# A change to a kernel

A Trainium2 kernel in raw Bass. Each change is traced through the code before it is run; then its result is given, and at the end why.

## The inputs

From the reference program:

~~~python
D_MODEL = 1024
BATCH = 1
SEQ = 256
DEPTH = 2
CTX_LEN = 256
GRID_W = 64
N_HEADS = 16
HEAD_DIM = D_MODEL // N_HEADS
D_FF = 2816
N_MIXERS = 2
NA_KH_MAX = 8
NA_KW = 16
NA_QC = 16
NA_KBW = 2 * NA_KW
CONV_W = 3
ROPE_BASE = 10000.0
N_MOD = 9
N_NA_LAYERS = (DEPTH + N_MIXERS - 1) // N_MIXERS
N_CONV_LAYERS = DEPTH // N_MIXERS
DN_ALPHA = (2.0 * DEPTH) ** 0.25
DN_BETA = (8.0 * DEPTH) ** -0.25
LN_EPS = 1e-6
N_META = 16
CHUNK = 128
PAD = CHUNK
ROPE_THETA = 10000.0
EPS = 1e-6
LB_FLOOR = 1e-30
RET_HEADS = 4
RET_DK = 128
RET_DV = 256
HG_HEADS = 8
HG_DK = 128
HG_DV = 128
DA_HEADS = 8
DA_DH = 64
DA_DV = 2 * DA_DH
N_BRANCH = 3
BRANCH_WIDTH = 1024
Q_BLOCK = 128
MASK_VALUE = -1e30
RET_QK_W = RET_HEADS * RET_DK
RET_V_W = RET_HEADS * RET_DV
HG_K_W = HG_HEADS * HG_DK
HG_V_W = HG_HEADS * HG_DV
DA_QK_W = DA_HEADS * 2 * DA_DH
DA_V_W = DA_HEADS * DA_DV
IN_WIDTH = sum(IN_SPLITS)
F32 = jnp.float32
_drawn_inputs = setup_inputs
def setup_inputs(seed=0):
    out = dict(first_inputs(seed))
    for name, value in second_inputs(seed + 1).items():
        if name != "x":
            out[name + "_2"] = value
    return out
def setup_inputs(seed=0):
    import zlib
    import numpy as np
    out = dict(_drawn_inputs(seed))
    spreads = {}
    factors = {'na_rpb': 26.951,
     'hg_lb_2': 13.119,
     'da_subln_g_2': 4.827,
     'norm_ffn_g_2': 2.842,
     'ffn_conv_b_2': 5.51,
     'norm_final_g_2': 8.114}
    for name, (base, spread) in spreads.items():
        noise = np.random.default_rng([zlib.crc32(name.encode()), seed]).standard_normal(out[name].shape)
        drawn = base * np.exp(spread * noise) if base else spread * noise
        out[name] = jnp.asarray(drawn.astype(out[name].dtype))
    for name, factor in factors.items():
        out[name] = (out[name] * factor).astype(out[name].dtype)
    return out
~~~

## The kernel

This version passes the check below. Parts that the changes do not touch are left out, as marked.

~~~python
from contextlib import ExitStack
import math
import numpy as np
import concourse.bass as bass
from concourse import mybir
F32 = mybir.dt.float32
F32R = mybir.dt.float32r
I32 = mybir.dt.int32
ALU = mybir.AluOpType
ACT = mybir.ActivationFunctionType
AX = mybir.AxisListType
P = 128
D = 1024
KT = D // P
F = 2816
FT = F // P
SEQ = 256
CTX = 256
N_META = 16
T1 = SEQ + CTX
T2 = N_META + SEQ
DEPTH = 2
PW = 512
UW = 256
NSLOT = 4
SHALLOW = ((0, 4), (4, 4))
DEEP = ((0, 4), (4, 4), (8, 4), (12, 4), (16, 3), (19, 3))
ADA = DEPTH * 9 * D // PW
ADA_FIRST = 4
NH, HD = 16, 64
GRID_W, GRID_H = 64, SEQ // 64
RH = 4
HH = 8
# ... lines 34 to 37 left out
TURN = 4
CHUNKS = ((0, 128), (128, 128), (256, 16))
LEVELS = (1, 2, 4, 8, 16, 32, 64)
NEG = -1e30
COLS = {}
_at = 0
for _name, _n in (("c", 2 * KT), ("ada_b", DEPTH * 9 * KT), ("ln_g", DEPTH * 3 * KT), ("ln_b", DEPTH * 3 * KT),
                  ("mix_g", DEPTH * KT), ("ffn_g", DEPTH * KT), ("final_g", KT), ("sc_w", 3 * KT),
                  ("conv_w", DEPTH * 3 * 2 * FT), ("conv_b", DEPTH * 2 * FT), ("hg_lb", DEPTH * KT),
                  ("subln", DEPTH), ("lam", DEPTH * 4)):
# ... lines 48 to 55 stand in the diff
def rotation(half, width):
    r = np.zeros((P, P), np.float32)
    for base in range(0, P, width):
# ... lines 59 to 62 left out
def first_constants():
    out = np.zeros((P, NC1), np.float32)
    out[:, 0:128] = np.eye(P)
    out[:, C1["rot"]:C1["rot"] + P] = rotation(HD // 4, HD // 2)
    t = np.arange(SEQ)
    inv = 10000.0 ** (-np.arange(HD // 4) / (HD // 4))
    for p in range(P):
# ... lines 70 to 72 left out
        out[p, C1["cos"]:C1["cos"] + SEQ] = np.cos(ang)
        out[p, C1["sin"]:C1["sin"] + SEQ] = np.sin(ang)
    for p in range(P):
# ... lines 76 to 82 stand in the diff
    out[:, 0:P] = rotation(64, 128)
    out[:, P:2 * P] = rotation(32, 64)
    pos = np.arange(T2, dtype=np.float32)
    for key, dim in (("_r", 128), ("_d", 64)):
        inv = (np.float32(10000.0) ** (-np.arange(0, dim, 2, dtype=np.float32) / np.float32(dim))).astype(np.float32)
        ang = inv[np.arange(P) % (dim // 2)][:, None] * pos[None, :]
        out[:, C2["cos" + key]:C2["cos" + key] + T2] = np.cos(ang)
        out[:, C2["sin" + key]:C2["sin" + key] + T2] = np.sin(ang)
# ... lines 91 to 96 left out
    reset[[t0 for t0, _ in CHUNKS]] = 0.0
# ... lines 98 to 106 left out
def gemm_steps(w):
    steps = []
    def add(name, units, src, layer=0, t0=0, T=SEQ, kch=SHALLOW, unroll=False):
        steps.append(dict(name=name, units=units, src=src, layer=layer, t0=t0, T=T, kch=kch, unroll=unroll))
    def plain(ap, col0=0):
        v = ap.rearrange("(k p) n -> p k n", p=P)
        def src(u, k0, nk):
# ... lines 114 to 117 left out
    def paired(ap, first, second):
        v = ap.rearrange("(k p) n -> p k n", p=P)
        def src(u, k0, nk):
# ... lines 121 to 144 left out
    for layer in range(DEPTH):
        w_in = w["w_in_2"][layer]
        for n, kinds in enumerate(((("store", 8, 0, 0), ("gate", 4, 2048, 16)),
# ... lines 148 to 150 left out
            for kind, units, at, tile in kinds:
                add(kind, units, plain(w_in, at), layer, T=T2)
                steps[-1]["tile"] = tile
                steps[-1]["after_rms"] = at == 0
            steps[-1]["mixer"] = n
            add("mgate", 4, plain(w_in, 10240 + n * D), layer, T=T2)
            add("branch", 4, plain(w["w_branch_2"][layer, n]), layer, T=T2)
            steps[-1]["n"] = n
        add("add", 4, plain(w["w_out_2"][layer]), layer, T=T2)
        steps[-1]["rms"] = ("ffn_g", layer)
        add("conv", FT, paired(w["w_ffn_in_2"][layer], 0, F), layer, T=T2)
# ... lines 162 to 175 stand in the diff
def ada_mix(s):
    Q = s["Q0"]
    for u in range(s["units"]):
        yield "unit", u, Q
        Q += 2
        for n in ada_after(u):
            yield "panel", n, Q
            Q += 4
RPB_W = 128
def two_block_kernel(nc, w, tokens, meta, cols_d, const1_d, const2_d, rpb_d, rpb_skew, out_d):
    steps, n_chunks = gemm_steps(w)
    ctx = ExitStack()
    with ctx:
# ... lines 189 to 195 left out
            def take(self, name, shape, dt=F32):
                off = (self.at + 31) // 32 * 32
                size = 4 * int(np.prod(shape[1:]))
                self.at = off + size
                assert self.at <= arena, (name, self.at, arena)
                return nc.alloc_sbuf_tensor_at(name, shape, dt, offset=off)
        R = Region(base)
        raw = R.take("raw", [P, NSLOT, 4, UW])
        high = R.take("high", [P, NSLOT, 4, UW], F32R)
        low = R.take("low", [P, NSLOT, 4, UW], F32R)
        x_at = R.at
        X = R.take("X", [P, KT, T1])
        cols = R.take("cols", [P, NCOL])
        con1 = R.take("con1", [P, NC1])
# ... lines 210 to 212 left out
        RS = R.take("RS", [P, 2, T1])
        epsc = R.take("epsc", [P, 2])
        dst = R.take("dst", [P, 4, 4])
# ... lines 216 to 221 left out
        GL = A.take("GL", [P, FT, T1], F32R)
        A2 = Region(inner)
        TC = A2.take("TC", [P, KT, T1])
# ... lines 225 to 232 stand in the diff
        scf = A3.take("scf", [P, 4 * 2 * KT])
        adarow = RS[:, 0, :]
        A4 = Region(inner)
        NQ = A4.take("NQ", [P, KT, SEQ])
        NK = A4.take("NK", [P, KT, T1])
# ... lines 238 to 251 left out
        H = B.take("H", [P, KT, T2])
# ... lines 253 to 257 left out
        Y = B.take("Y", [P, KT, T2])
# ... lines 259 to 266 left out
        MI = B.take("MI", [P, 24, T2])
        MJ = B.take("MJ", [P, 8, T2])
        MG = B.take("MG", [P, 8, T2])
        assert B.at <= arena - 4 * NC2 - 96
        QB = Region(oh_at).take("QB", [P, KT, T2])
        QB1 = Region(x_at).take("QB1", [P, KT, T2])
        DEC = Region(x_at).take("DEC", [P, 3 * RH, T2])
        EX = Region(sx_at).take("EX", [P, KT, T2])
# ... lines 275 to 282 left out
        PS = ctx.enter_context(nc.psum_tensor("PS", [P, 8, PW], F32))
# ... lines 284 to 288 left out
        s_raw = [sem(f"raw_slot{q}_loaded") for q in range(NSLOT)]
        s_raw0 = [sem(f"raw_first_panel{n}_loaded") for n in range(ADA_FIRST)]
        s_high = sem("high_chunks")
        s_low = sem("low_chunks")
        s_chunk = sem("chunks_multiplied")
# ... lines 294 to 302 left out
        s_silu = sem("silu_c_steps")
        s_sc4 = sem("silu_c_ready")
# ... lines 305 to 319 left out
        for s in steps:
            s["act0"], s["mid0"], s["hid0"], s["gb0"] = act, mid, hid, gb
            act += ACTS.get(s["name"], 0) * s["units"]
            mid += MIDS.get(s["name"], 0) * s["units"]
            hid += HIDS.get(s["name"], 0) * s["units"]
            gb += (1 if s["name"] == "conv" else 0) * s["units"]
        def rolled(s):
            return s["units"] > 4 and not s["unroll"]
        def slot_of(s, p, c):
            return (len(s["kch"]) * p + c) % NSLOT
# ... lines 330 to 338 stand in the diff
                    for Q, slot, nk in ahead(s, i, p):
                        split(Q, slot, nk)
                    if first and not p and between:
# ... lines 342 to 344 left out
            if rolled(s):
                with eng.Fori(1, s["units"] // 2) as i:
                    two(i)
# ... lines 348 to 357 stand in the diff
            return ap.rearrange("p a t -> p (a t)")
        def bc(ap, n):
            return bass.AP(ap.tensor, ap.offset, [ap.ap[0], [0, n], *ap.ap[1:]])
        def sm(name, c=0):
            names = ("ag", "ag_", "gate", "gate_", "xg", "xb", "ab", "ab_", "lbm0", "lbm1", "olb0", "olb1",
                     "sub", "lam", "t0", "t1", "t2", "t3")
            at = names.index(name + "_" * c) * KT
            return small[:, at:at + KT]
        def smcol(name, n, c=0, w=1):
            names = ("ag", "ag_", "gate", "gate_", "xg", "xb", "ab", "ab_", "lbm0", "lbm1", "olb0", "olb1",
                     "sub", "lam", "t0", "t1", "t2", "t3")
            return small[:, bass.ds(names.index(name + "_" * c) * KT + n, w)]
        SUM_BANK, VAR_BANK, COL_BANK = 4, 5, 6
# ... lines 371 to 451 left out
        ident = con1[:, 0:P]
# ... lines 453 to 482 left out
        def tail_act_high(act, n, hh, h):
            ne = 2 if n == 0 else 1
            act.wait_ge(s_ot, hh + 1)
            nc.scalar.copy(OH[:, h * ne:(h + 1) * ne, :], SY[:, hh % 2, 0:ne, :]).then_inc(s_oth, 1)
# ... lines 487 to 500 left out
        def tail_dve_low(dve, n, hh, h):
# ... lines 502 to 505 left out
            nc.vector.tensor_tensor(OL[:, t, :], sy, OH[:, t, :].bitcast(F32), ALU.subtract).then_inc(s_tail_low, 1)
# ... lines 507 to 517 left out
        def rope_pe(pe, rot, first, n):
            for u in range(n):
                if first + u >= 2:
                    pe.wait_ge(s_rope1, first + u - 1)
                nc.tensor.matmul(PS[:, 6 + u % 2, 0:T2], rot, MI[:, u, :], start=True, stop=True).then_inc(s_rot, 1)
        def rope_dve(dve, sin, first, n):
            for u in range(n):
                dve.wait_ge(s_rot, first + u + 1)
                if u >= 2:
                    dve.wait_ge(s_rope2, first + u - 1)
# ... lines 528 to 532 left out
        def rope_add(dve, first, u):
            dve.wait_ge(s_rope1, first + u + 1)
            dve.wait_ge(s_ropec, first + u + 1)
            nc.vector.tensor_tensor(MI[:, u, :], MI[:, u, :], SX[:, u % 2, 0, :], ALU.add).then_inc(s_rope2, 1)
        def rope_pool(pool, cos, first, n):
            for u in range(n):
                pool.wait_ge(s_rot, first + u + 1)
                nc.gpsimd.tensor_tensor(MI[:, u, :], MI[:, u, :], cos, ALU.mult).then_inc(s_ropec, 1)
# ... lines 541 to 697 left out
        def da_dve(dve, link, layer):
# ... lines 699 to 708 left out
            for t in range(DU + 11):
# ... lines 710 to 723 left out
                if 1 <= t <= DU:
# ... lines 725 to 737 left out
                    nc.vector.tensor_reduce(dst[0:wd, u % 4, 0:2], s, AX.X, ALU.max, negate=True).then_inc(s_dx, 1)
# ... lines 739 to 743 left out
        Q_, CBT, K_ = MI[:, 0:8, :], MI[:, 8:16, :], MI[:, 16:24, :]
# ... lines 745 to 856 left out
        def hg_act(act, layer):
# ... lines 858 to 871 left out
            for u in range(HH // 2 + 2):
# ... lines 873 to 878 left out
                if u >= 2:
                    v = u - 2
                    act.wait_ge(s_ot, u0 + v + 1)
                    nc.scalar.copy(OH[:, 2 * v:2 * v + 2, :], SY[:, v % 2, :, :]).then_inc(s_oth, 1)
# ... lines 883 to 896 left out
        def left_exponents(pool, layer, n):
# ... lines 898 to 903 left out
            left, _, _ = halves((EX, MJ)[n % 2][:], LEVELS[n])
            cl, _, ref = halves(CBT, LEVELS[n])
            nc.gpsimd.tensor_tensor(left, ref, cl, ALU.subtract).then_inc(s_hp, 1)
# ... lines 907 to 944 left out
        def right_exponents(dve, layer, n):
# ... lines 946 to 951 left out
            _, er, _ = halves((EX, MJ)[n % 2][:], LEVELS[n])
            _, cr, ref = halves(CBT, LEVELS[n])
            nc.vector.tensor_tensor(er, cr, ref, ALU.subtract).then_inc(s_hr, 1)
        def level_operands(dve, layer, n):
            s = LEVELS[n]
            el, er, _ = halves((EX, MJ)[n % 2][:], s)
            kl, _, _ = halves(K_, s)
            _, qr, _ = halves(Q_, s)
            bl, br, _ = halves((QB, QB1)[n % 2][:], s)
# ... lines 961 to 965 left out
        def hg_dve(dve, link, layer):
            t, d, a, p = HT * layer, HDV * layer, HAC * layer, HPO * layer
            def pick(n):
# ... lines 969 to 974 left out
                for c, (t0, wd) in enumerate(CHUNKS):
                    mask = con2[0:wd, m:m + wd].bitcast(I32)
                    if n:
# ... lines 978 to 980 left out
                        src = PS[0:wd, level_bank(n - 1) + c, 0:HH * wd // 2]
# ... lines 982 to 992 left out
            def end_exponents():
# ... lines 994 to 997 left out
                nc.vector.tensor_tensor(e2, ref, c2, ALU.subtract).then_inc(s_hd, 1)
# ... lines 999 to 1022 left out
            for u in range(HH // 2 + 1):
# ... lines 1024 to 1030 left out
                if u:
                    v = u - 1
                    dve.wait_ge(s_oth, u0 + v + 1)
                    nc.vector.tensor_tensor(OL[:, 2 * v:2 * v + 2, :], SY[:, v % 2, :, :],
                                            OH[:, 2 * v:2 * v + 2, :].bitcast(F32),
                                            ALU.subtract).then_inc(s_tail_low, 1)
        NU = 4 * KT
        def na_pe(pe, U_end):
# ... lines 1039 to 1046 left out
            for u in range(2 * KT):
                if u >= 2:
                    pe.wait_ge(s_nr1, u - 1)
                src = NQ if u < KT else NK
                nc.tensor.matmul(PS[:, 6 + u % 2, 0:SEQ], con1[:, C1["rot"]:C1["rot"] + P], src[:, u % KT, 0:SEQ],
                                 start=True, stop=True).then_inc(s_nrot, 1)
# ... lines 1053 to 1082 left out
        def na_act(act):
# ... lines 1084 to 1090 left out
            for t in range(NU + 8):
                if 5 <= t < NU + 5:
# ... lines 1093 to 1096 left out
                    nc.scalar.copy(PT[:, u % 2, :], PS[:, 2 + u % 2, :]).then_inc(s_nc, 1)
# ... lines 1098 to 1102 left out
                if t >= 7 and (t - 7) % 4 == 3:
                    hp = (t - 7) // 4
                    act.wait_ge(s_no, 4 * hp + 4)
                    nc.scalar.copy(XH[:, hp, 0:SEQ], PS[:, 6 + hp % 2, 0:SEQ]).then_inc(s_no_high, 1)
        def na_dve(dve, link):
# ... lines 1108 to 1110 left out
            nc.vector.tensor_tensor(sm("t2"), a1, sm("t0"), ALU.subtract).then_inc(s_lb, 1)
            dve.wait_ge(s_bias, 16 * 12)
            colmask = con1[:, C1["colmask"]:C1["colmask"] + GRID_W]
            nc.vector.tensor_tensor(TB[:].rearrange("p h j c -> p (h j) c"), TB[:].rearrange("p h j c -> p (h j) c"),
                                    bc(colmask, 6 * NH), ALU.add)
            sin = con1[:, C1["sin"]:C1["sin"] + SEQ]
            for u in range(2 * KT):
                x = (NQ if u < KT else NK)[:, u % KT, 0:SEQ]
                dve.wait_ge(s_nrot, u + 1)
                nc.vector.tensor_tensor(ROT[:, u % 2, :], PS[:, 6 + u % 2, 0:SEQ], sin, ALU.mult).then_inc(s_nr1, 1)
# ... lines 1121 to 1143 left out
        def na_low(dve, hp):
            dve.wait_ge(s_no_high, hp + 1)
            nc.vector.tensor_tensor(XL[:, hp, 0:SEQ], PS[:, 6 + hp % 2, 0:SEQ], XH[:, hp, 0:SEQ].bitcast(F32),
                                    ALU.subtract).then_inc(s_no_low, 1)
        def na_pool(pool):
            for u in range(2 * KT):
                x = (NQ if u < KT else NK)[:, u % KT, 0:SEQ]
                pool.wait_ge(s_nrot, u + 1)
                nc.gpsimd.tensor_tensor(x, x, con1[:, C1["cos"]:C1["cos"] + SEQ], ALU.mult).then_inc(s_nrc, 1)
# ... lines 1153 to 1168 left out
        def rms_act(act, m):
# ... lines 1170 to 1174 left out
            if m < 4:
                for k in range(0, KT, 2):
                    act.wait_ge(s_rmod, KT * m + k + 2)
                    nc.scalar.copy(NHh[:, k:k + 2, :], TN[:, k:k + 2, :]).then_inc(s_rxh, 1)
        def rms_dve(dve, m, name, layer):
# ... lines 1180 to 1184 left out
            if m < 4:
                for hf in range(2):
                    k = slice(4 * hf, 4 * hf + 4)
                    dve.wait_ge(s_rxh, 4 * m + 2 * hf + 2)
                    nc.vector.tensor_tensor(NHl[:, k, :], TN[:, k, :], NHh[:, k, :].bitcast(F32),
                                            ALU.subtract).then_inc(s_rxl, 1)
        block = ctx.enter_context(nc.Block())
        @block.sync
        def _(sp):
            def ada_src(n, c):
                layer, i = divmod(n, ADA // DEPTH)
                v = w["ada_w"][layer].rearrange("(k p) n -> p k n", p=P)
                return [v[:, 2 * c + x, PW * i:PW * i + PW] for x in range(2)]
            def load(dst, loaded, parts):
                for src, ks, ns in parts:
                    sp.dma_start(dst[:, ks, ns], src).then_inc(loaded, 16)
            def load_ada(dst, loaded, n, c):
# ... lines 1202 to 1214 stand in the diff
                    load_ada(raw0[:, 4 * n + c], s_raw0[n], n, c)
            for s in steps:
                if s.get("with_ada"):
# ... lines 1218 to 1228 stand in the diff
                        for p in range(2):
                            load_unit(s, i, p)
                else:
                    for i in range(s["units"] // 2):
                        for p in range(2):
                            load_unit(s, i, p)
            sp.wait_ge(s_modd_final, KT)
            sp.dma_start(out_d, TN[:, :, N_META:T2]).then_inc(s_out, 16)
            sp.wait_ge(s_out, 16)
        @block.tensor
        def _(pe):
            for _ in range(4):
                pe.sem_inc(s_chunk, 1)
# ... lines 1242 to 1270 stand in the diff
            ada_columns(0)
            for s in steps:
                name, T, t0 = s["name"], s["T"], s["t0"]
# ... lines 1274 to 1279 left out
                elif name == "res":
                    mh, ml = (XH, XL) if (s["layer"] == 0 and s["r"] == 1) else (GH, GL)
                elif name in ("store", "gate", "forget", "mgate", "conv"):
                    mh, ml = NHh, NHl
                elif name == "branch":
                    mh, ml = OH, OL
                elif name == "add":
                    mh, ml = (NHh, NHl) if len(s["kch"]) == 2 else (G2H, G2L)
                def rows_ready(u, c, k_end):
# ... lines 1289 to 1294 left out
                    if len(s["kch"]) > 2:
                        pe.wait_ge(s_hl, s["hid0"] + 2 - FT + k_end)
                    if name == "add" and len(s["kch"]) == 2:
# ... lines 1298 to 1307 stand in the diff
                        slot = (slot0 + c) % NSLOT
                        for j in range(2):
                            out = bank(p, j)[:, :, 0:T].rearrange("p a n -> p (a n)")
                            for k in range(nk):
                                wh = high[:, slot, k, j * P:(j + 1) * P]
                                wl = low[:, slot, k, j * P:(j + 1) * P]
                                xh, xl = mh[:, k0 + k, t0:t0 + T], ml[:, k0 + k, t0:t0 + T]
                                nc.tensor.matmul(out, wh, xh, start=(k0 + k == 0), stop=False)
                                nc.tensor.matmul(out, wh, xl, start=False, stop=False)
                                last = nc.tensor.matmul(out, wl, xh, start=False,
                                                        stop=(c == len(kch) - 1 and k == nk - 1))
                        last.then_inc(s_chunk, 1)
                def sum_pair(v):
                    pe.wait_ge(s_free, s["U0"] + v + 3)
                    return ones_pair(SUM_BANK, X, T, v)
                U_end, nch = s["U0"] + s["units"], len(s["kch"])
                if s.get("with_ada"):
# ... lines 1325 to 1331 stand in the diff
                        else:
                            ada_panel(n, Q)
                            if n % TURN == TURN - 1:
                                due = n // TURN
                    ada_columns(due)
# ... lines 1337 to 1348 stand in the diff
                            rms_pe_pair(pe, rmss, u - 1)
                if s.get("norm"):
# ... lines 1351 to 1366 left out
                    (ret_pe, hg_pe, da_pe)[s["mixer"]](pe, s["layer"], U_end)
                    pe.wait_ge(s_ot, tail_count(s["layer"], s["mixer"]))
# ... lines 1369 to 1379 stand in the diff
                    T = T1 if m < 2 else SEQ
                    nc.scalar.copy(XH[:, k:k + 2, 0:T], TQ[:, k:k + 2, 0:T]).then_inc(s_xh, 1)
            def residual_rows(m, T):
                for k in range(KT):
                    dst = X[:, k, 0:T] if m < 5 else H[:, k, N_META:T2]
                    nc.scalar.activation(dst, TC[:, k, 0:T], ACT.Identity, bias=sm("xb")[:, k:k + 1],
                                         scale=sm("xg")[:, k:k + 1]).then_inc(s_res, 1)
            rows_due = None
# ... lines 1388 to 1400 stand in the diff
                def epilogue(u, p):
                    U = s["U0"] + u
                    done = s["Q0"] + len(s["kch"]) * (u + 1) + 4
                    if name == "glu":
                        act.wait_ge(s_hl, s["hid0"] + u + 1)
                        act.wait_ge(s_chunk, done)
                        nc.scalar.activation(SG[:, p:p + 1, 0:T], bank(p, 0)[:, :, 0:T],
                                             ACT.Sigmoid).then_inc(s_act, 1)
                        act.wait_ge(s_free, U + 3)
                        nc.scalar.copy(GH[:, bass.ds(u, 1), 0:T], SG[:, p:p + 1, 0:T]).then_inc(s_hh, 1)
                    elif name == "cgate":
                        act.wait_ge(s_chunk, done)
                        act.wait_ge(s_free, U + 1)
                        nc.scalar.copy(SG[:, p:p + 1, 0:T], bank(p, 0)[:, :, 0:T]).then_inc(s_act, 1)
                    elif name == "bgate":
                        act.wait_ge(s_free, U + 3)
                        nc.scalar.copy(GH[:, bass.ds(2 * u, 2), 0:T],
                                       SG[:, p, :].rearrange("p (a t) -> p a t", a=2)).then_inc(s_hh, 1)
                    elif name in ("gate", "mgate"):
                        act.wait_ge(s_chunk, done)
                        nc.scalar.activation(gate_room(s, 2 * u), bank(p, 0, 2)[:, :, 0:T],
                                             ACT.Sigmoid).then_inc(s_act, 1)
                    elif name == "forget":
                        act.wait_ge(s_chunk, done)
# ... lines 1425 to 1428 left out
                    elif name == "conv":
                        act.wait_ge(s_chunk, done)
                        for j in range(2):
                            ft = FT * j + u
                            nc.scalar.activation(CB[:, 2 * p + j:2 * p + j + 1, :], bank(p, j)[:, :, 0:T], ACT.Identity,
                                                 bias=col("conv_b", s["layer"] * 2 * FT + ft),
                                                 scale=col("conv_w", (3 * s["layer"] + 2) * 2 * FT + ft)
                                                 ).then_inc(s_act, 1)
                        act.wait_ge(s_free, U + 3)
# ... lines 1438 to 1440 left out
                        nc.scalar.copy(G2H[:, bass.ds(u, 1), :], SG2[:, 2 + p:3 + p, :]).then_inc(s_hh, 1)
                    elif name == "add":
                        rms_act_pair(act, rmss, u, s["U0"] + 4)
# ... lines 1444 to 1446 left out
                if rows_due is not None:
# ... lines 1448 to 1453 left out
                if name == "store" and s["tile"] == 24:
                    def between():
# ... lines 1456 to 1463 stand in the diff
                            nc.scalar.activation(SG[:, n % 2, :], bank(n % 2, 0)[:, 0, :], ACT.Sigmoid).then_inc(s_act, 1)
                            act.wait_ge(s_free, s["U0"] + n + 3)
                            nc.scalar.copy(GH[:, n, :], SG[:, n % 2, :]).then_inc(s_hh, 1)
                else:
                    behind(act, s, split_high, epilogue, between)
                if name == "gate" and s["tile"] == 32:
                    level_exps(act, s["layer"], 0)
                if s.get("norm"):
                    m = norms
                    for q in range(4):
                        k = slice(2 * q, 2 * q + 2)
# ... lines 1475 to 1477 left out
                    nc.scalar.activation(RS[:, 0, 0:T], PS[:, VAR_BANK, 0:T], ACT.Ln, bias=epsc[:, 0:1],
# ... lines 1479 to 1504 left out
                if name == "branch" and s["n"] == 2:
                    for hf in range(2):
                        k = slice(4 * hf, 4 * hf + 4)
                        act.wait_ge(s_yadd, 8 * s["layer"] + 2 * hf + 6)
                        nc.scalar.copy(NHh[:, k, :], Y[:, k, :]).then_inc(s_yh, 1)
        @block.vector
        def _(dve):
            chain = [0]
            def link(ins):
                chain[0] += 1
                ins.then_inc(s_chain, 1)
                dve.wait_ge(s_chain, chain[0])
            norms = rmss = 0
            for _ in range(4):
# ... lines 1519 to 1529 stand in the diff
                return [mod[:, c, at + x * KT:at + (x + 1) * KT] for x in range(3)]
            def columns(m):
                layer, r = divmod(m, 3)
                ng = (layer * 3 + r - 1) if m else None
                for c in range(2 if m < 2 else 1):
                    shift, scale, _ = vectors(m, c)
# ... lines 1536 to 1546 left out
            def modulate(m, src, T, before=None):
# ... lines 1548 to 1556 left out
                def x_low(hf):
                    k = slice(4 * hf, 4 * hf + 4)
                    dve.wait_ge(s_xh, 4 * m + 2 * hf + 2)
                    nc.vector.tensor_tensor(XL[:, k, 0:T], TQ[:, k, 0:T], XH[:, k, 0:T].bitcast(F32),
                                            ALU.subtract).then_inc(s_xl, 1)
# ... lines 1562 to 1569 left out
            def ada_rows(t):
                dve.wait_ge(s_chunk, ada_chunk(TURN * t + TURN - 1) + 8)
                if t:
                    dve.wait_ge(s_adacols, t)
                nc.vector.tensor_copy(adarow, PS[:, SUM_BANK + t % 2, :]).then_inc(s_adarow, 1)
            def ada_chunk(n):
# ... lines 1576 to 1605 stand in the diff
            columns(0)
            dve.wait_ge(s_tokens, 48)
            modulate(0, X, T1)
            for s in steps:
# ... lines 1610 to 1612 left out
                def epilogue(u, p):
                    U = s["U0"] + u
                    done = s["Q0"] + len(s["kch"]) * (u + 1) + 4
                    if name == "glu":
                        glu_hidden(u, p)
                    elif name == "res":
                        dve.wait_ge(s_chunk, done)
# ... lines 1620 to 1629 left out
                    elif name in ("q", "k", "v"):
                        dve.wait_ge(s_chunk, done)
# ... lines 1632 to 1637 left out
                    elif name == "cgate":
# ... lines 1639 to 1642 left out
                        dve.wait_ge(s_free, U + 3)
# ... lines 1644 to 1653 left out
                    elif name == "bgate":
                        dve.wait_ge(s_chunk, done)
# ... lines 1656 to 1659 left out
                    elif name == "store":
                        dve.wait_ge(s_chunk, done)
                        dst = MJ[:, bass.ds(2 * u, 2), :] if s["tile"] == 24 else MI[:, bass.ds(s["tile"] + 2 * u, 2), :]
                        nc.vector.tensor_copy(dst, bank(p, 0, 2)[:, :, 0:T]).then_inc(s_free, 1)
# ... lines 1664 to 1667 left out
                    elif name in ("forget", "mgate"):
                        n = 2 if name == "forget" else 1
                        dve.wait_ge(s_act, s["act0"] + n * (u + 1))
                        dve.wait_ge(s_free, U + 2)
# ... lines 1672 to 1674 left out
                    elif name == "branch":
                        dve.wait_ge(s_chunk, done)
                        f = bass.ds(2 * u, 2)
                        ps = bank(p, 0, 2)[:, :, 0:T]
                        dst = Y if s["n"] == 0 else MG
                        nc.vector.tensor_tensor(dst[:, f, :], MG[:, f, :], ps, ALU.mult).then_inc(s_free, 1)
                        if s["n"]:
                            dve.wait_ge(s_free, U + 3)
                            nc.vector.tensor_tensor(Y[:, f, :], Y[:, f, :], MG[:, f, :], ALU.add).then_inc(s_yadd, 1)
                    elif name == "add":
                        dve.wait_ge(s_chunk, done)
# ... lines 1686 to 1719 left out
                    def between():
                        hg_cumulate(dve, link, s["layer"])
                        right_exponents(dve, s["layer"], 0)
# ... lines 1723 to 1730 stand in the diff
                                ada_modulation(due)
                                due = None
                        elif n % TURN == TURN - 1:
                            due = n // TURN
                            ada_rows(due)
                    ada_modulation(due)
                    dve.wait_ge(s_mod, ADA // TURN)
                    gates(0)
                else:
                    behind(dve, s, split_low, epilogue, between)
# ... lines 1741 to 1776 left out
                if name == "branch" and s["n"] == 2:
                    for hf in range(2):
                        k = slice(4 * hf, 4 * hf + 4)
                        dve.wait_ge(s_yh, 2 * s["layer"] + hf + 1)
                        nc.vector.tensor_tensor(NHl[:, k, :], Y[:, k, :], NHh[:, k, :].bitcast(F32),
                                                ALU.subtract).then_inc(s_yl, 1)
        @block.gpsimd
        def _(pool):
            pool.sem_inc(s_hl, 1)
            pool.sem_inc(s_hl, 1)
            pool.dma_start(cols[:], cols_d).then_inc(s_tokens, 16)
            pool.wait_ge(s_tokens, 16)
            pool.dma_start(con1[:], const1_d).then_inc(s_tokens, 16)
# ... lines 1790 to 1796 left out
            def hidden_low(s, u, p):
# ... lines 1798 to 1809 left out
                nc.gpsimd.tensor_tensor(out, x, h.bitcast(F32), ALU.subtract).then_inc(s_hl, 1)
            for s in steps:
# ... lines 1812 to 1820 left out
                if s["name"] == "res" and s["layer"] == 0 and s["r"] == 0:
# ... lines 1822 to 1824 left out
                    for j in range(6):
                        pool.wait_ge(s_free, U_end + 3 + j)
                        for rp in range(2):
                            src = bass.AP(rpb_skew.tensor, (1 - rp + j) * RPB_W + GRID_W - 1,
                                          [[NH * 7 * RPB_W - 1, GRID_W], [7 * RPB_W, NH], [1, GRID_W]])
                            pool.dma_start(TB[64 * rp:64 * rp + 64, :, j, :], src).then_inc(s_bias, 16)
# ... lines 1831 to 1846 left out
def kernel(**inputs):
# ... lines 1848 to 1856 left out
    cols = np.concatenate([
# ... lines 1858 to 1876 left out
~~~

## The check

Each version is built for the chip and then run in the instruction-level simulator with its race detector on. The run must end, and the outputs must be finite and agree with the reference within bounds. A version can fail by a data race, a semaphore race, a deadlock, NaN or inf, wrong values, a read of memory that it has not written, or a refusal by the build. The simulator fills memory that was never written with NaN and refuses most reads of bytes that still belong to an earlier tile. The race detector takes semaphore waits and drains, with what follows from them, as order. Queue order serves between TensorE's matmuls and transposes, except in the row-tile case below; on another engine it does not order a compute instruction's write after an earlier compute instruction's read, whatever the distance. It also counts as data races, when nothing orders them, two engines on one PSUM bank and 32-partition quadrant, reads included; two matmuls from different row tiles of one tiling mode into one bank and quadrant; and two Pool instructions in which different Q7 cores both read or both write the same 16 partitions, the cores being counted from each operand's start partition. A wait on an engine's compute instruction covers its earlier compute instructions. Most reads of SBUF or PSUM bytes last written under another tensor's name are refused, padding included.

## Change 1, to the kernel above

~~~diff
--- before.py
+++ after.py
@@ -48,8 +48,8 @@
     COLS[_name] = _at
     _at += _n
 NCOL = _at
-C1 = {"ident": 0, "rot": 128, "cos": 256, "sin": 512, "colmask": 768}
-NC1 = 832
+C1 = {"ident": 0, "rot": 128, "cos": 256, "sin": 512, "colmask": 768, "fold": 832}
+NC1 = 840
 C2 = {"rot_r": 0, "rot_d": 128, "cos_r": 256, "sin_r": 528, "cos_d": 800, "sin_d": 1072,
       "gap": 1344, "dmask": 2160, "reset": 2976, "levels": 3248}
 NC2 = 3248 + 8 * 128
@@ -76,7 +76,9 @@
         start = min(max(p % GRID_W - 8, 0), GRID_W - 16)
         row = np.full(GRID_W, NEG, np.float32)
         row[start:start + 16] = 0.0
-        out[p, C1["colmask"]:] = row
+        out[p, C1["colmask"]:C1["fold"]] = row
+        if p % 32 < 2 * TURN:
+            out[p, C1["fold"] + p % 32] = 1.0
     return out
 def second_constants():
     out = np.zeros((P, NC2), np.float32)
@@ -162,14 +164,15 @@
         steps[-1]["after_rms"] = True
         add("add", 4, plain(w["w_ffn_out_2"][layer]), layer, T=T2, kch=DEEP)
         steps[-1]["rms"] = ("mix_g", layer + 1) if layer + 1 < DEPTH else ("final_g", 0)
-    U, Q = 0, 4 * ADA_FIRST
+    U, Q, S = 0, 4 * ADA_FIRST, 0
     for s in steps:
-        s["U0"], s["Q0"] = U, Q
+        s["U0"], s["Q0"], s["S0"] = U, Q, S
         U += s["units"]
         Q += s["units"] * len(s["kch"])
+        S += s["units"] * len(s["kch"])
         if s.get("with_ada"):
             Q += 4 * (ADA - ADA_FIRST)
-    return steps, Q
+    return steps, S
 def ada_after(u):
     n = ADA - ADA_FIRST
     return range(ADA_FIRST + u * n // FT, ADA_FIRST + (u + 1) * n // FT)
@@ -225,8 +228,8 @@
         TQ = A2.take("TQ", [P, KT, T1])
         E1 = Region(A.at)
         SG = E1.take("SG", [P, 2, T1])
-        SC0 = 4 * (TURN - 1)
-        SC4 = E1.take("SC4", [P, KT, SC0 + P], F32R)
+        SC0 = 2 * (TURN - 1)
+        SCW = E1.take("SCW", [P, KT, SC0 + 32])
         e1_end = E1.at
         A3 = Region(inner)
         raw0 = A3.take("raw0", [P, 4 * ADA_FIRST, 4, UW])
@@ -330,9 +333,9 @@
         def ahead(s, i, p):
             nch = len(s["kch"])
             for c in range(nch):
-                Q = s["Q0"] + 2 * nch * i + nch * p + c + 3
-                if not isinstance(Q, int) or Q < n_chunks:
-                    yield Q, slot_of(s, p, c + 3), s["kch"][c + 3][1] if c + 3 < nch else 4
+                S = s["S0"] + 2 * nch * i + nch * p + c + 3
+                if not isinstance(S, int) or S < n_chunks:
+                    yield S, slot_of(s, p, c + 3), s["kch"][c + 3][1] if c + 3 < nch else 4
         def behind(eng, s, split, epilogue, between=None):
             def two(i, first=False):
                 for p in range(2):
@@ -348,10 +351,8 @@
             else:
                 for i in range(1, s["units"] // 2):
                     two(i)
-        def raw_of(Q, slot):
-            if isinstance(Q, int) and Q < 4 * ADA_FIRST:
-                return raw0[:, Q], s_raw0[Q // 4], 128
-            return raw[:, slot], s_raw[slot], 8 * (Q - slot) - 96
+        def mix_chunks(s):
+            return [Q + c for kind, _, Q in ada_mix(s) if kind == "unit" for c in range(2)]
         def col(name, n=0, w=1):
             return cols[:, bass.ds(COLS[name] + n, w)]
         def flat(ap):
@@ -1202,13 +1203,20 @@
                 for x, src in enumerate(ada_src(n, c)):
                     d = dst[:, 2 * x:2 * x + 2, :].rearrange("p a n -> p (a n)")
                     sp.dma_start(d, src).then_inc(loaded, 16)
-            def slot_free(Q):
-                if not isinstance(Q, int) or Q >= 4 * ADA_FIRST + NSLOT:
-                    sp.wait_ge(s_low, Q + 1)
+            def slot_free(Q, s):
+                mixed = mix_chunks(steps[0])
+                if s is steps[0] and Q - NSLOT in mixed:
+                    sp.wait_ge(s_low, mixed.index(Q - NSLOT) + 5)
+                elif s is steps[0] and Q >= s["Q0"] + NSLOT:
+                    sp.wait_ge(s_chunk, Q + 1)
+                elif s is not steps[0] and isinstance(Q, int) and Q < s["Q0"] + NSLOT and s is steps[1]:
+                    sp.wait_ge(s_chunk, Q + 1)
+                elif s is not steps[0]:
+                    sp.wait_ge(s_low, Q - 4 * ADA + 1)
             def load_unit(s, i, p):
                 for c, (k0, nk) in enumerate(s["kch"]):
                     Q, slot = s["Q0"] + len(s["kch"]) * (2 * i + p) + c, slot_of(s, p, c)
-                    slot_free(Q)
+                    slot_free(Q, s)
                     load(raw[:, slot], s_raw[slot], s["src"](2 * i + p, k0, nk))
             for n in range(ADA_FIRST):
                 for c in range(4):
@@ -1218,11 +1226,11 @@
                     for kind, n, Q in ada_mix(s):
                         if kind == "unit":
                             for c, (k0, nk) in enumerate(s["kch"]):
-                                slot_free(Q + c)
+                                slot_free(Q + c, s)
                                 load(raw[:, (Q + c) % NSLOT], s_raw[(Q + c) % NSLOT], s["src"](n, k0, nk))
                         else:
                             for c in range(4):
-                                slot_free(Q + c)
+                                slot_free(Q + c, s)
                                 load_ada(raw[:, (Q + c) % NSLOT], s_raw[(Q + c) % NSLOT], n, c)
                 elif rolled(s):
                     with sp.Fori(0, s["units"] // 2) as i:
@@ -1242,29 +1250,35 @@
             norms = rmss = 0
             def ada_panel(n, Q):
                 t, x = divmod(n, TURN)
-                out = PS[:, SUM_BANK + t % 2, :]
                 if x == 0 and t >= 2:
                     pe.wait_ge(s_adarow, t - 1)
-                for c in range(4):
-                    pe.wait_ge(s_low, Q + c + 5)
-                    slot = (Q + c) % NSLOT
-                    for k in (2 * c, 2 * c + 1):
-                        part = slice(2 * (k % 2), 2 * (k % 2) + 2)
-                        sc = SC4[:, k, SC0 - 4 * x:SC0 - 4 * x + P]
-                        nc.tensor.matmul(out, sc, high[:, slot, part, :].rearrange("p a n -> p (a n)"),
-                                         start=(x == 0 and k == 0), stop=False)
-                        last = nc.tensor.matmul(out, sc, low[:, slot, part, :].rearrange("p a n -> p (a n)"),
-                                                start=False, stop=(x == TURN - 1 and k == KT - 1))
-                    last.then_inc(s_chunk, 1)
+                if n < ADA_FIRST:
+                    pe.wait_ge(s_raw0[n], 128)
+                for h in range(2):
+                    for g in range(4):
+                        k = 4 * h + g
+                        c, part = k // 2, slice(2 * (k % 2), 2 * (k % 2) + 2)
+                        if n >= ADA_FIRST and k % 2 == 0:
+                            pe.wait_ge(s_raw[(Q + c) % NSLOT], raw_count(Q + c))
+                        src = raw0[:, Q + c, part, :] if n < ADA_FIRST else raw[:, (Q + c) % NSLOT, part, :]
+                        last = nc.tensor.matmul(PS[32 * g:32 * g + 32, SUM_BANK + t % 2, :],
+                                                SCW[:, k, SC0 - 2 * x:SC0 - 2 * x + 32],
+                                                src.rearrange("p a n -> p (a n)"), start=(x == 0 and h == 0),
+                                                stop=(x == TURN - 1 and h == 1))
+                        if k % 2:
+                            last.then_inc(s_chunk, 1)
+            def raw_count(Q):
+                return 32 * ((Q - 4 * ADA_FIRST) // NSLOT + 1)
             def ada_columns(t):
                 pe.wait_ge(s_adarow, t + 1)
                 if t:
                     pe.wait_ge(s_mod, t)
                 for j in range(4):
-                    last = nc.tensor.matmul(PS[:, COL_BANK, 4 * TURN * j:4 * TURN * (j + 1)],
-                                            adarow[:, j * P:(j + 1) * P], con1[:, 0:4 * TURN], start=True, stop=True)
+                    last = nc.tensor.matmul(PS[:, COL_BANK, 2 * TURN * j:2 * TURN * (j + 1)],
+                                            adarow[:, j * P:(j + 1) * P], con1[:, C1["fold"]:C1["fold"] + 2 * TURN],
+                                            start=True, stop=True)
                 last.then_inc(s_adacols, 1)
-            pe.wait_ge(s_sc4, 2)
+            pe.wait_ge(s_sc4, 3)
             for n in range(ADA_FIRST):
                 ada_panel(n, 4 * n)
             pe.wait_ge(s_tokens, 48)
@@ -1298,10 +1312,10 @@
                         pe.wait_ge(s_yl, 2 * s["layer"] + c + 1)
                     if name == "res" and s["r"] == 1 and s["layer"]:
                         pe.wait_ge(s_hl, s["hid0"] + 2 * c)
-                def gemm_unit(u, p, Q, slot0):
+                def gemm_unit(u, p, S, slot0):
                     kch = s["kch"]
                     for c, (k0, nk) in enumerate(kch):
-                        pe.wait_ge(s_low, Q + c + 5)
+                        pe.wait_ge(s_low, S + c + 5)
                         rows_ready(u, c, k0 + nk)
                         if c == 0:
                             pe.wait_ge(s_free, s["U0"] + u + 1)
@@ -1325,7 +1339,7 @@
                     due = None
                     for kind, n, Q in ada_mix(s):
                         if kind == "unit":
-                            gemm_unit(n, n % 2, Q, Q % NSLOT)
+                            gemm_unit(n, n % 2, 2 * n, Q % NSLOT)
                             if due is not None:
                                 ada_columns(due)
                                 due = None
@@ -1337,12 +1351,12 @@
                 elif rolled(s):
                     with pe.Fori(0, s["units"] // 2) as i:
                         for p in range(2):
-                            gemm_unit(2 * i + p, p, s["Q0"] + nch * (2 * i + p), slot_of(s, p, 0))
+                            gemm_unit(2 * i + p, p, s["S0"] + nch * (2 * i + p), slot_of(s, p, 0))
                 else:
                     if s.get("norm") and norms == 0:
                         pe.wait_ge(s_ones, 1)
                     for u in range(s["units"]):
-                        gemm_unit(u, u % 2, s["Q0"] + nch * u, slot_of(s, u % 2, 0))
+                        gemm_unit(u, u % 2, s["S0"] + nch * u, slot_of(s, u % 2, 0))
                         if u and s.get("norm"):
                             sum_pair(u - 1)
                         if u and s.get("rms"):
@@ -1369,11 +1383,11 @@
         @block.scalar
         def _(act):
             norms = rmss = 0
-            def split_high(Q, slot, nk):
-                src, loaded, count = raw_of(Q, slot)
-                act.wait_ge(loaded, count)
+            def split_high(S, slot, nk, mixed=None):
+                Q = S + 4 * ADA if mixed is None else mixed[S]
+                act.wait_ge(s_raw[slot], 8 * (Q - slot) - 96)
                 act.wait_ge(s_chunk, Q + 1)
-                nc.scalar.copy(high[:, slot, 0:nk, :], src[:, 0:nk, :]).then_inc(s_high, 1)
+                nc.scalar.copy(high[:, slot, 0:nk, :], raw[:, slot, 0:nk, :]).then_inc(s_high, 1)
             def split_x_high(m):
                 for k in range(0, KT, 2):
                     act.wait_ge(s_modd, KT * m + k + 2)
@@ -1388,13 +1402,9 @@
             act.wait_ge(s_tokens, 16)
             cin = cols[:, COLS["c"]:COLS["c"] + 2 * KT]
             nc.scalar.activation(scf[:, 0:2 * KT], cin, ACT.Sigmoid).then_inc(s_silu, 1)
-            act.wait_ge(s_sc4, 1)
-            scv = scf[:, 2 * KT:4 * KT].rearrange("p (c k) -> p c k", c=2)
-            for c in range(2):
-                last = nc.scalar.copy(SC4[:, :, SC0 + 2 * c], scv[:, c, :])
-            last.then_inc(s_silu, 1)
-            for Q in range(4 * ADA_FIRST + 3):
-                split_high(Q, Q % NSLOT, 4)
+            mixed = mix_chunks(steps[0]) + [steps[1]["Q0"] + x for x in range(3)]
+            for S in range(3):
+                split_high(S, mixed[S] % NSLOT, 4, mixed)
             split_x_high(0)
             for s in steps:
                 name, T = s["name"], s["T"]
@@ -1456,8 +1466,8 @@
                         hg_logs(act, s["layer"])
                 if s.get("with_ada"):
                     for kind, n, Q in ada_mix(s):
-                        for x in range(Q + 3, Q + (5 if kind == "unit" else 7)):
-                            split_high(x, x % NSLOT, 4)
+                        for x in (2 * n + 3, 2 * n + 4) if kind == "unit" else ():
+                            split_high(x, mixed[x] % NSLOT, 4, mixed)
                         if kind == "unit":
                             act.wait_ge(s_hl, s["hid0"] + n + 1)
                             act.wait_ge(s_chunk, Q + 6)
@@ -1519,11 +1529,10 @@
                 dve.sem_inc(s_low, 1)
             for _ in range(2):
                 dve.sem_inc(s_free, 1)
-            def split_low(Q, slot, nk):
-                src = raw_of(Q, slot)[0]
-                dve.wait_ge(s_high, Q + 1)
-                nc.vector.tensor_tensor(low[:, slot, 0:nk, :], src[:, 0:nk, :], high[:, slot, 0:nk, :].bitcast(F32),
-                                        ALU.subtract).then_inc(s_low, 1)
+            def split_low(S, slot, nk):
+                dve.wait_ge(s_high, S + 1)
+                nc.vector.tensor_tensor(low[:, slot, 0:nk, :], raw[:, slot, 0:nk, :],
+                                        high[:, slot, 0:nk, :].bitcast(F32), ALU.subtract).then_inc(s_low, 1)
             def vectors(m, c):
                 layer, r = divmod(m, 3)
                 at = 9 * KT * layer + 3 * r * KT
@@ -1576,30 +1585,25 @@
                 return 4 * n if n < ADA_FIRST else next(Q for kind, x, Q in ada_mix(steps[0]) if (kind, x) == ("panel", n))
             def ada_modulation(t):
                 dve.wait_ge(s_adacols, t + 1)
-                parts = PS[:, COL_BANK, 0:16 * TURN].rearrange("p (j x c) -> p c x j", j=4, c=4)
+                parts = PS[:, COL_BANK, 0:8 * TURN].rearrange("p (j x c) -> p c x j", j=4, c=2)
                 at = slice(4 * TURN * t, 4 * TURN * (t + 1))
                 bias = col("ada_b", 4 * TURN * t, 4 * TURN).rearrange("p (x j) -> p x j", j=4)
                 dst = [mod[:, c, at].rearrange("p (x j) -> p x j", j=4) for c in range(2)]
                 for c in range(2):
-                    last = nc.vector.tensor_tensor(dst[c], parts[:, 2 * c], bias, ALU.add)
-                link(last)
-                for c in range(2):
-                    last = nc.vector.tensor_tensor(dst[c], dst[c], parts[:, 2 * c + 1], ALU.add)
+                    last = nc.vector.tensor_tensor(dst[c], parts[:, c], bias, ALU.add)
                 last.then_inc(s_mod, 1)
             nc.vector.memset(epsc[:], EPS)
             nc.vector.memset(ones[:], 1.0).then_inc(s_ones, 1)
-            link(nc.vector.memset(SC4[:].bitcast(I32), 0))
+            nc.vector.memset(SCW[:], 0.0).then_inc(s_sc4, 1)
             dve.wait_ge(s_silu, 1)
-            cin = cols[:, COLS["c"]:COLS["c"] + 2 * KT]
-            nc.vector.tensor_tensor(scf[:, 2 * KT:4 * KT], cin, scf[:, 0:2 * KT], ALU.mult).then_inc(s_sc4, 1)
-            dve.wait_ge(s_silu, 2)
-            scv = scf[:, 2 * KT:4 * KT].rearrange("p (c k) -> p c k", c=2)
+            dve.wait_ge(s_sc4, 1)
+            cin = cols[:, COLS["c"]:COLS["c"] + 2 * KT].rearrange("p (c k) -> p c k", c=2)
+            sig = scf[:, 0:2 * KT].rearrange("p (c k) -> p c k", c=2)
             for c in range(2):
-                last = nc.vector.tensor_tensor(SC4[:, :, SC0 + 2 * c + 1], scv[:, c, :],
-                                               SC4[:, :, SC0 + 2 * c].bitcast(F32), ALU.subtract)
-            last.then_inc(s_sc4, 1)
-            for Q in range(4 * ADA_FIRST + 3):
-                split_low(Q, Q % NSLOT, 4)
+                nc.vector.tensor_tensor(SCW[:, :, SC0 + c], cin[:, c, :], sig[:, c, :], ALU.mult).then_inc(s_sc4, 1)
+            mixed = mix_chunks(steps[0]) + [steps[1]["Q0"] + x for x in range(3)]
+            for S in range(3):
+                split_low(S, mixed[S] % NSLOT, 4)
             ada_rows(0)
             ada_modulation(0)
             dve.wait_ge(s_mod, 1)
@@ -1723,8 +1727,8 @@
                 if s.get("with_ada"):
                     due = None
                     for kind, n, Q in ada_mix(s):
-                        for x in range(Q + 3, Q + (5 if kind == "unit" else 7)):
-                            split_low(x, x % NSLOT, 4)
+                        for x in (2 * n + 3, 2 * n + 4) if kind == "unit" else ():
+                            split_low(x, mixed[x] % NSLOT, 4)
                         if kind == "unit":
                             glu_hidden(n, n % 2)
                             if due is not None:
~~~

### Trace

**Step 1. Inventory.**
- Constants: `C1["fold"]` at 832, `NC1` 840, ones at `fold + p % 32` where `p % 32 < 8`.
- `gemm_steps`: a second counter `S0` counts only split (gemm) chunks; it returns `S`.
- Buffers: `SC4` (F32R, 140 wide) becomes `SCW` (F32, 38 wide), `SC0` = 6.
- `ahead` counts in `S`; `raw_of` goes; `mix_chunks` lists the Q numbers of the unit chunks.
- SP: `slot_free(Q, s)` waits on `s_low` or `s_chunk`.
- PE: `ada_panel` multiplies raw fp32 into four partition quadrants of bank 4 or 5; `ada_columns` folds through `con1` into bank 6; `s_sc4` wait is 3; `gemm_unit` waits `s_low` by `S`.
- ACT: `split_high` takes S and `mixed`; three splits before the steps; in `ada_mix`, two splits per unit.
- DVE: `split_low` likewise; `ada_modulation` loses one add; `SCW` is written directly.

**Step 2. Fold layout.** Slice `SC0 - 2*x : +32` puts column `SC0 + c` at output row 2x+c of each quadrant. Adarow rows are 32g+2x+c, and `fold` sums over g into column 2x+c. `parts` reads `(j x c)` from 4·8 = 32 columns. The values fit, and `colmask` still gets 832−768 = 64 entries.

**Step 3. Panel matmuls.** K is 128 partitions, M is 32, N is 512, output starts at 0/32/64/96. The Trainium skill (TensorE page) gives exactly those starts for column tiles. `start` on h=0 clears only that quadrant's bits by the PSUM page, so the second start, in another quadrant, does no harm to the first. Every quadrant gets k=g and then k=4+g. There is one row tile only, so no row-tile conflict.

**Step 4. SCW readiness.** Does the PE read before the data? Memset gives `s_sc4` 1, the two products give 3, and PE has `pe.wait_ge(s_sc4, 3)`. DVE waits `s_silu` 1 for `scf`. Closed.

**Step 5. raw0 reuse by TQ.** PE now reads `raw0`. `ada_rows(0)` waits `s_chunk >= ada_chunk(3)+8 = 20`, which is 4 initial plus 16 panel chunks, and `modulate(0, X, T1)` is after it. Closed, provided that wait can be met by the time DVE gets there.

**Step 6. Numbering of the mix.** `ADA` = 36, `4*ADA_FIRST` = 16, FT = 22. `ada_after(0)` = range(4, 5), so: unit 0 is Q 16, 17; panel 4 is 18..21; unit 1 is 22, 23; panel 5 is 24..27; unit 2 is 28, 29; panels 6 and 7 are 30..37; unit 3 is 38, 39; panel 8 is 40..43; unit 4 is 44, 45. `mixed` starts 16, 17, 22, 23, 28, 29, 38, 39, 44. Slots: Q%4 equals S%4 for each. For later steps Q = S+144: step 1 has S0 = 44, Q0 = 16+44+128 = 188 = 44+144. The numbering is consistent.

**Step 7. First trips on ACT.** `for S in range(3): split_high(S, mixed[S] % NSLOT, 4, mixed)`.
- S=0: Q=16, waits `s_raw[0]` 32 and `s_chunk` 17. PE starts from 4 and adds 4 per panel, so after panel 3 it holds 20. Met.
- S=1: Q=17, `s_chunk` 18. Met.
- S=2: Q=22, waits `s_raw[2]` 8·20−96 = 64 and `s_chunk` 23.

For the raw load of Q=22, SP does `slot_free(22)`: 18 is not in `mixed`, 22 >= 20, so SP also waits `s_chunk` 23. Can `s_chunk` reach 23 at this point? That needs 19 chunks, 0..18, thus the first chunk of panel 4.

**Step 8. What PE needs to get there.** PE after panels 0..3: `pe.wait_ge(s_tokens, 48)`, then `ada_columns(0)`, whose first line is `pe.wait_ge(s_adarow, 1)`. Only afterwards does the step loop run unit 0 and panel 4. `s_adarow` is raised by `ada_rows(0)` on DVE.

**Step 9. What DVE needs to get there.** DVE runs `for S in range(3): split_low(...)` before `ada_rows(0)`. `split_low(2)` does `dve.wait_ge(s_high, 3)`. The third `s_high` comes from ACT's `split_high(2)`, which is held on `s_chunk` 23. The circle closes:
- ACT waits for `s_chunk` 23, with the value at 20;
- DVE waits for `s_high` 3, with the value at 2;
- PE waits for `s_adarow` 1, with the value at 0;
- SP waits for `s_chunk` 23 before loading Q=22.

Does anything else raise `s_chunk` or `s_adarow`? The printed increments are `pe.sem_inc` four times, `ada_panel`, `gemm_unit`, and `ada_rows`. None comes from an unblocked engine. Pool raises neither there.

**Step 10. Did the earlier numbering have this circle?** The removed loop ran `range(4*ADA_FIRST + 3)`, up to Q=18, needing `s_chunk` 19, below 20. So the old look-ahead stopped within what PE finishes before `ada_columns(0)`. Three chunks ahead in S now spans panel 4 as well. The disagreement with the old count is therefore real.

**Step 11. Same pattern later.** At unit 2 ACT runs `split_high(8)`, Q=44, needing `s_chunk` 45, thus chunk 40 of panel 8. PE must pass `ada_columns(1)` first, which needs `ada_rows(1)`, placed on DVE after `split_low(8)`. That is a second circle of the same kind, never reached.

**Step 12. Remaining places.** `raw_count(Q)` gives 32 for Q=18, equal to 8·(18−2)−96 = 32. The dropped `link` in `ada_modulation` leaves two adds to disjoint `dst[c]`, and `last.then_inc(s_mod, 1)` covers both. The region growth is 32 bytes in `con1`; the full space total rests on left-out lines.

**Step 13. Weighing.** The circle of steps 7 to 9 holds on every schedule, because each wait is in program order on its own engine and no value can differ. Nothing before it shows a race or an illegal operand: the column tiles and the `SCW` hand-off close. The forecast is a hang at start-up, with `s_chunk` at 20.

Verdict before the run: it deadlocks (chance of passing: 3 in 100).

### Result

The version deadlocked.

~~~text
DeadlockException: Deadlock detected!
simulate(): machine quiescent with 37 timeline(s) still parked — deadlock:
  core 0 I-156: parked on SemWait { wait: SyncWait { sync_type: semaphore, id: 115, ant_name: Some("chunks_multiplied"), wait_mode: sem_ge_imm, wait_value: Some(23), wait_reg: None }, receive_overhead_ns: 0 }
  core 0 I-17179: parked on SemWait { wait: SyncWait { sync_type: semaphore, id: 107, ant_name: Some("raw_slot2_loaded"), wait_mode: sem_ge_imm, wait_value: Some(64), wait_reg: None }, receive_overhead_ns: 4 }
  core 0 I-20790: parked on SemWait { wait: SyncWait { sync_type: semaphore, id: 113, ant_name: Some("high_chunks"), wait_mode: sem_ge_imm, wait_value: Some(3), wait_reg: None }, receive_overhead_ns: 7 }
  core 0 I-25268: parked on SemWait { wait: SyncWait { sync_type: semaphore, id: 133, ant_name: Some("modulated_tiles"), wait_mode: sem_ge_imm, wait_value: Some(8), wait_reg: None }, receive_overhead_ns: 35 }
[cut]
~~~

## Trying a fix

Steps 7 to 9 found this circle: `chunks_multiplied` held below 23, `raw_slot2_loaded` below 64, `high_chunks` below 3. Step 11 names its repetition at unit 2. Splits must reach only the next unit's two chunks until unit 21, which hands over chunks 44 to 46.

~~~diff
--- before.py
+++ after.py
@@ -1404,5 +1404,5 @@
             nc.scalar.activation(scf[:, 0:2 * KT], cin, ACT.Sigmoid).then_inc(s_silu, 1)
             mixed = mix_chunks(steps[0]) + [steps[1]["Q0"] + x for x in range(3)]
-            for S in range(3):
+            for S in range(2):
                 split_high(S, mixed[S] % NSLOT, 4, mixed)
             split_x_high(0)
@@ -1467,5 +1467,5 @@
                 if s.get("with_ada"):
                     for kind, n, Q in ada_mix(s):
-                        for x in (2 * n + 3, 2 * n + 4) if kind == "unit" else ():
+                        for x in range(2 * n + 2, 2 * n + (5 if n == FT - 1 else 4)) if kind == "unit" else ():
                             split_high(x, mixed[x] % NSLOT, 4, mixed)
                         if kind == "unit":
@@ -1603,5 +1603,5 @@
                 nc.vector.tensor_tensor(SCW[:, :, SC0 + c], cin[:, c, :], sig[:, c, :], ALU.mult).then_inc(s_sc4, 1)
             mixed = mix_chunks(steps[0]) + [steps[1]["Q0"] + x for x in range(3)]
-            for S in range(3):
+            for S in range(2):
                 split_low(S, mixed[S] % NSLOT, 4)
             ada_rows(0)
@@ -1728,5 +1728,5 @@
                     due = None
                     for kind, n, Q in ada_mix(s):
-                        for x in (2 * n + 3, 2 * n + 4) if kind == "unit" else ():
+                        for x in range(2 * n + 2, 2 * n + (5 if n == FT - 1 else 4)) if kind == "unit" else ():
                             split_low(x, mixed[x] % NSLOT, 4)
                         if kind == "unit":
~~~

Before unit 0 only Q=16 and 17 are split, needing `s_chunk` 18 of the available 20. At unit n the waits reach the last panel before unit n+1, and every `ada_rows` the PE needs on that path already stands earlier on DVE. Unit 21 splits 44, 45 and 46, so step 1 still starts at 47. The remaining risk is a fault in `ada_columns` or the fold, neither of which ran before the hang, or in a left-out wait. Chance of passing: 82 in 100.

The patched version passed the check.

The run confirms that the circle at start-up and its repetition at unit 2 are gone; the fold, `ada_columns` and step 1's hand-over also passed. It was not run on a chip, and the edits were not run singly. The patch cures the fault and keeps the raw panel multiplies. It gives up the third chunk of look-ahead inside the mix.

## Why change 1 failed

The deciding rule is the code's wait graph: a look-ahead counted in split chunks still draws on raw slots that are freed in the order of all chunks. Before the change both counts were one, and the first loop ended at Q=18, whose slot wait of 19 lay below the 20 that the first panels give. A chip would hang as well: the Trainium skill's page on debugging hangs lists unsatisfiable semaphore waits as a cause (not run).

The trace in hindsight. The forecast was right. Steps 7 to 9 decided it, with step 8 fixing that `ada_columns(0)` precedes chunk 18.

Step 9 is false in "ACT waits for `s_chunk` 23, with the value at 20": `split_high` first waits on `s_raw[slot]`, so scalar is parked on `s_raw[2]` 64, as the message shows; the `s_chunk` 23 wait is sync's. The circle stands.

Step 11's second circle recounts correctly (Q=44 needs chunk 40, behind `ada_columns(1)`). In the patched version Q=44 is split at unit 3, after `ada_rows(1)`.

Step 5 rests on left-out lines of `modulate`. The patched version keeps the column tiles, the `SCW` hand-off and the fold, so those doubts are settled for the simulator.

To carry over. When a look-ahead is recounted over only some of the chunks that share a ring of slots, convert each prefetched item back to the full chunk number. Then check that its load and slot waits need nothing that the waiting engines must themselves release later.
